# A change to a kernel

A Trainium2 kernel in raw Bass. Each change is traced through the code before it is run; then its result is given, and at the end why.

## The inputs

From the reference program:

~~~python
D_MODEL = 1024
BATCH = 1
SEQ = 512
DEPTH = 2
GRID_W = 64
CTX_LEN = 256
HEAD_DIM = 64
FOURIER_GROUPS = 4
FOURIER_GROUP_DIM = 64
FOURIER_WIDTH = FOURIER_GROUPS * FOURIER_GROUP_DIM
RET_HEADS = 4
RET_DK = 64
RET_DV = 64
RET_QK_WIDTH = RET_HEADS * RET_DK
RET_WIDTH = RET_HEADS * RET_DV
RET_CHUNK = 128
ATT_HEADS = 8
ATT_KV_HEADS = 2
ATT_GROUP = ATT_HEADS // ATT_KV_HEADS
ATT_WIDTH = ATT_HEADS * HEAD_DIM
ATT_KV_WIDTH = ATT_KV_HEADS * HEAD_DIM
WINDOW = 128
ATT_BLOCK = 128
KEY_SPAN = ATT_BLOCK + 2 * WINDOW
D_MIX = FOURIER_WIDTH + RET_WIDTH + ATT_WIDTH
D_FF = 2816
N_MOD = 9
ROPE_BASE = 10000.0
ROPE_AXIS_PAIRS = HEAD_DIM // 4
NORM_EPS = 1e-6
NEG_INF = -1e30
IN_SIZES = (FOURIER_WIDTH, RET_QK_WIDTH, RET_QK_WIDTH, RET_WIDTH, RET_WIDTH, ATT_WIDTH, ATT_KV_WIDTH, ATT_KV_WIDTH)
IN_OFFSETS = tuple(int(o) for o in np.cumsum(IN_SIZES)[:-1])
D_IN = int(sum(IN_SIZES))
kernel_name = 'hybrid_fourier_retention_swa_macaron_dit'
def setup_inputs(seed: int = 0) -> dict:
    key = jax.random.key(seed)
    ks = jax.random.split(key, 16)
    nrm = jax.random.normal
    f32 = jnp.float32
    x = nrm(ks[0], (BATCH, SEQ, D_MODEL), f32)
    c = nrm(ks[1], (BATCH, D_MODEL), f32)
    ctx = nrm(ks[2], (BATCH, CTX_LEN, D_MODEL), f32)
    c_ctx = nrm(ks[3], (D_MODEL,), f32)
    norm_w = 1.0 + 0.05 * nrm(ks[4], (DEPTH, 3, D_MODEL), f32)
    w_ada = nrm(ks[5], (DEPTH, D_MODEL, N_MOD * D_MODEL), f32) * (0.5 * D_MODEL ** -0.5)
    b_ada = 0.02 * nrm(ks[6], (DEPTH, N_MOD * D_MODEL), f32)
    ffn_w_in = nrm(ks[7], (DEPTH, 2, D_MODEL, 2 * D_FF), f32) * (D_MODEL ** -0.5)
    ffn_w_out = nrm(ks[8], (DEPTH, 2, D_FF, D_MODEL), f32) * (D_FF ** -0.5)
    w_in = nrm(ks[9], (DEPTH, D_MODEL, D_IN), f32) * (D_MODEL ** -0.5)
    w_o = nrm(ks[10], (DEPTH, D_MIX, D_MODEL), f32) * (D_MIX ** -0.5)
    base_logit = jnp.asarray(np.log(2.0 ** (5.0 + np.arange(RET_HEADS)) - 1.0).astype(np.float32))
    ret_decay = base_logit[None, None, :] + 0.1 * nrm(ks[11], (DEPTH, 2, RET_HEADS), f32)
    ret_gn_w = 1.0 + 0.05 * nrm(ks[12], (DEPTH, RET_WIDTH), f32)
    attn_sink = 0.5 * nrm(ks[13], (DEPTH, ATT_HEADS), f32)
    final_norm_w = 1.0 + 0.05 * nrm(ks[14], (D_MODEL,), f32)
    return {'x': x, 'c': c, 'ctx': ctx, 'c_ctx': c_ctx, 'norm_w': norm_w, 'w_ada': w_ada, 'b_ada': b_ada,
            'ffn_w_in': ffn_w_in, 'ffn_w_out': ffn_w_out, 'w_in': w_in, 'w_o': w_o, 'ret_decay': ret_decay,
            'ret_gn_w': ret_gn_w, 'attn_sink': attn_sink, 'final_norm_w': final_norm_w}
def setup_inputs(seed=0):
    import zlib
    import numpy as np
    out = dict(_drawn_inputs(seed))
    spreads = {}
    factors = {'ret_gn_w': 8.0, 'attn_sink': 44.893}
    for name, (base, spread) in spreads.items():
        noise = np.random.default_rng([zlib.crc32(name.encode()), seed]).standard_normal(out[name].shape)
        drawn = base * np.exp(spread * noise) if base else spread * noise
        out[name] = jnp.asarray(drawn.astype(out[name].dtype))
    for name, factor in factors.items():
        out[name] = (out[name] * factor).astype(out[name].dtype)
    return out
~~~

## The kernel

This version passes the check below. Parts that the changes do not touch are left out, as marked.

~~~python
import numpy as np
import concourse.bass as bass
from concourse import mybir
from contextlib import ExitStack
P = 128
D = 1024
KD = D // P
SEQ = 512
CTX = 256
TOK = SEQ + CTX
DEPTH = 2
DFF = 2816
HALF = DFF // P // 2
NMOD = 9
MT = NMOD * KD
# ... lines 16 to 22 left out
F_T, RQ_T, RK_T, RV_T, RG_T, AQ_T, AK_T, AV_T = 0, 2, 4, 6, 8, 10, 14, 15
# ... lines 24 to 60 left out
def transformer(nc, x, c, ctx_in, c_ctx, norm_w, w_ada, b_ada, ffn_w_in, ffn_w_out, w_in, w_o,
# ... lines 62 to 68 left out
    with ctx:
        def sem(name):
            return ctx.enter_context(nc.semaphore(name))
        sizes = dict(h=KD * TOK * 4, xhi=KD * TOK * 4, xlo=KD * TOK * 4, ahi=HALF * TOK * 4,
# ... lines 73 to 81 left out
        a0, x0, m0 = start["ahi"], start["xhi"], start["m"]
# ... lines 83 to 87 left out
        xhi = place("xhi", [P, KD, TOK], f32r, start["xhi"])
        xlo = place("xlo", [P, KD, TOK], f32r, start["xlo"])
# ... lines 90 to 96 left out
        rstd = place("rstd", [P, TOK], f32, m0)
        tnorm = place("tnorm", [P, 4, TOK], f32, m0 + TOK * 4)
# ... lines 99 to 113 left out
        ysum = [place(f"ysum{ft}", [P, TOK], f32, start["xlo"] + ft * TOK * 4) for ft in range(2)]
        ysin = [place(f"ysin{ft}", [P, TOK], f32, x0 + ft * TOK * 4) for ft in range(2)]
        vret = place("vret", [P, TOK // P, 2 * P], f32, m0)
        xlo0 = start["xlo"]
# ... lines 118 to 155 left out
        bias = sb("bias", [P, DEPTH * MT])
# ... lines 157 to 159 left out
        mod = sb("mod", [P, DEPTH * MT, 2])
        acol = sb("acol", [P, KD, 2])
# ... lines 162 to 209 left out
        s_r = sem("rstd_ready")
        s_t = sem("scaled_ready")
        s_xh = sem("xhi_ready")
        s_xn = sem("xn_ready")
        s_coef = sem("coef_ready")
# ... lines 215 to 266 left out
        phases = []
        for l in range(DEPTH):
            for kind, m in (("ffn", 3 * l), ("mix", 3 * l + 1), ("ffn", 3 * l + 2)):
                if kind == "ffn":
                    for hf in range(2):
                        phases.append(("in", l, m, hf, 2 * HALF, KD))
                        phases.append(("out", l, m, hf, KD, HALF))
                else:
                    phases.append(("win", l, m, 0, WIN_TILES, KD))
                    phases.append(("wo", l, m, 0, KD, KD))
        def dmas(kind, j):
            return 3 if kind == "wo" else 2 if kind == "win" and AQ_T <= 2 * j < AK_T else 1
        first, pair, loads = [], 0, 0
        for ph in phases:
            first.append((pair, loads))
            pair += ph[4] // 2
            loads += sum(dmas(ph[0], j) for j in range(ph[4] // 2))
        def pair0(i):
            return first[i][0]
        def read_value(i, j):
            return j + (pair0(i) + 2)
        def raw_value(i, j):
            kind = phases[i][0]
            if kind == "win":
                return 16 * (first[i][1] + sum(dmas(kind, a) for a in range(j + 1)))
            return j * (16 * dmas(kind, 0)) + 16 * (first[i][1] + dmas(kind, 0))
        def tokens(i):
            kind, l, m = phases[i][:3]
            return SEQ if l == DEPTH - 1 and (kind == "wo" or m == NS - 1) else TOK
        def h_value(m, k):
            if m == 0:
                return 1
            i = max(i for i, ph in enumerate(phases) if ph[2] == m - 1)
            return read_value(i, k // 2)
        def next_norm(i):
            kind, l, m, hf = phases[i][:4]
            return m + 1 if (kind == "wo" or (kind == "out" and hf)) and m + 1 < NS else None
        def norm_tokens(m):
            return SEQ if m == NS - 1 else TOK
        def norm_parts(m):
            cut = SEQ if norm_tokens(m) == TOK else SEQ // 2
            return [(0, cut), (cut, norm_tokens(m))]
        def acc_count(m, part, n):
            base = 2 if m == 0 else (KD + 2) + (KD + 4) * (m - 1) + 2
            return base + n + 1 + (2 * part if m and n >= KD - 2 else 0)
        def sq_count(m, part, n):
            base = 0 if m == 0 else KD + (KD + 2) * (m - 1)
            return base + n + 1 + (2 * part if m and n >= KD - 2 else 0)
        def coef_count(m, k):
            return k // 2 + 1 if m == 0 else KD // 2 + m
        def xn_count(m, part, k):
# ... lines 318 to 323 stand in the diff
            skip = 1 if kind == "in" and hf == 0 else 0
            count = {"in": in_steps, "out": out_steps}.get(kind, 0)
            b += 2 * (in_steps if kind == "out" else 0) - 2 * skip
            runs, at = [], 0
            if skip:
                runs, at = [(0, 1, None, l)], 1
            while at < min(count + skip, n):
                layer = (b + 2 * at) // MT
                end = min(count + skip, n, ((layer + 1) * MT - b) // 2)
                runs.append((at, end, b, layer))
                at = end
            if at < n:
                runs.append((at, n, None, l))
            return runs
        def sum_value(t, i):
            return i * ADA_TILES + ADA_TILES // 2 * (t - ADA_FIRST)
        ret_blocks = TOK // P
        def att_units(l):
            blocks = range(TOK // P if l < DEPTH - 1 else SEQ // P)
            return [(n, t, s) for t in range(GROUP) for n in blocks for s in range(KV_HEADS)]
        def pair_units(l):
            return len(att_units(l)) // GROUP
        turn_order = [4, 5, 0, 3, 1, 2]
        fwd, bwd = [4, 5, 0, 1, 2, 3], [5, 4, 3, 2, 1, 0]
        def ret_turns(l):
            order = [4, 5, 1, 2, 0, 3] if l < DEPTH - 1 else [1, 2, 0, 3]
            return [(p, tt) for p in range(RH // 2) for tt in order]
        def cross_count(l, tt):
            step = max(fwd.index(tt), bwd.index(tt))
            return 2 * step if l < DEPTH - 1 else 2 * (step - 1)
        def local_keys(n):
            if n >= SEQ // P:
                return 0, 0
            lo, hi = max(n - 1, 0), min(n + 1, SEQ // P - 1)
            return lo, hi - lo + 1
# ... lines 359 to 362 left out
        def _(sp):
            for l in range(DEPTH):
                sp.dma_start(rows[0:MT, l, :], b_ada[l].rearrange("(r q) -> r q", q=P)).then_inc(s_rows, 16)
# ... lines 366 to 375 left out
            def load_ada(t, i, layer):
                c0 = (t - layer * MT) * P
# ... lines 378 to 385 left out
            def load_unit(i, s, j, src, wait):
                if wait is not None:
                    sp.wait_ge(s_w[s], wait)
                if phases[i][0] == "wo":
# ... lines 390 to 392 left out
                else:
                    sp.dma_start(raw[:, s, 0:phases[i][5]], src).then_inc(s_raw[s], 16)
            def ffn_in_src(l, m, col):
                return ffn_w_in[l, m % 3 // 2][:, col].rearrange("(k p) n -> p k n", p=P)
            for i, (kind, l, m, hf, units, kt) in enumerate(phases):
                j0 = pair0(i)
                if kind == "in":
# ... lines 400 to 406 left out
                elif kind == "out":
# ... lines 408 to 414 left out
                if kind in ("in", "out"):
                    for a, e, b, layer in ada_runs(i, units // 2):
# ... lines 417 to 431 left out
                        if kind == "in" and hf == 0 and a == 0:
                            load_step(0, b, layer)
                            continue
                        if kind == "in" and hf == 0 and a == 1 and b is not None:
                            load_step(1, None, layer)
                            sp.wait_ge(s_xn, xn_count(m, 1, KD - 1))
# ... lines 438 to 441 left out
                elif kind == "win":
                    for n in range(WIN_TILES):
                        if n == 4:
                            sp.wait_ge(s_xn, xn_count(m, 1, KD - 1))
# ... lines 446 to 476 left out
        def _(pool):
# ... lines 478 to 480 left out
            def low(out, src, high):
                return nc.gpsimd.tensor_tensor(out, src, high.bitcast(f32), ALU.subtract)
            for l in range(DEPTH):
# ... lines 484 to 493 left out
                for v in range(KV_HEADS):
                    own = slice(HD * v, HD * v + HD)
                    pool.wait_ge(s_kh[l], 2 * v + 2)
                    for half in range(2):
                        low(ak_lo[v][HD * half:HD * half + HD, :], z[own, AK_T, :], ak_hi[v][own, :]
                            ).then_inc(s_kl[l], 1)
                for t in range(GROUP):
                    for v in range(KV_HEADS):
# ... lines 502 to 504 left out
                        low(st[oth, 0:tq], z[own, AQ_T + t, 0:tq], st[own, 0:tq]).then_inc(s_ql[l], 1)
        @blk.tensor
        def _(pe):
            def split_product(s, kt, i, hi, lo, t, before):
                parts = [(0, SEQ)] + ([(SEQ, TOK)] if t == TOK else [])
                last = None
                for k in range(kt):
                    if before is not None:
                        before(k)
                    for n, (w, v) in enumerate(((whi, hi), (whi, lo), (wlo, hi))):
                        for p0, p1 in parts:
                            last = nc.tensor.matmul(pg[s][:, p0:p1], w[:, s, k], v[:, k, p0:p1],
                                                    start=(k == 0 and n == 0), stop=(k == kt - 1 and n == 2))
                last.then_inc(s_unit[s], 1)
            def unit(i, s, j, hi, lo, t, before=None):
                pe.wait_ge(s_w[s], j + (pair0(i) + 1))
                pe.wait_ge(s_free[s], read_value(i, j - 1))
                split_product(s, phases[i][5], i, hi, lo, t, before)
# ... lines 523 to 531 left out
            for r, n in enumerate((MT, MT, 68)):
# ... lines 533 to 560 left out
            def square_sums(m, part_):
                p0, p1 = norm_parts(m)[part_]
                pe.wait_ge(s_acc, acc_count(m, part_, KD - 1))
                nc.tensor.matmul(pn[:, 512 * part_:512 * part_ + p1 - p0], ones[:, :], rstd[:, p0:p1],
                                 start=True, stop=True).then_inc(s_ss, 1)
            def part_product(s, k, kt, hi, lo, p0, p1, c0):
                for n, (w, v) in enumerate(((whi, hi), (whi, lo), (wlo, hi))):
                    last = nc.tensor.matmul(pg[s][:, c0:c0 + p1 - p0], w[:, s, k], v[:, k, p0:p1],
                                            start=(k == 0 and n == 0), stop=(k == kt - 1 and n == 2))
                return last
            def last_pair(i, hi, lo):
                m, kt, j = next_norm(i), phases[i][5], phases[i][4] // 2 - 1
                for part_, (p0, p1) in enumerate(norm_parts(m)):
                    for s in range(2):
# ... lines 575 to 577 left out
                        for k in range(kt):
                            last = part_product(s, k, kt, hi, lo, p0, p1, 512 * part_)
# ... lines 580 to 582 left out
            def first_pair(i, t):
                m = phases[i][2]
                parts = norm_parts(m) if t == norm_tokens(m) else norm_parts(m)[0:1]
# ... lines 586 to 592 left out
                for part_, (p0, p1) in enumerate(parts):
# ... lines 594 to 601 left out
                    for s, k in order:
# ... lines 603 to 605 left out
                        if s == 0:
                            pe.wait_ge(s_xn, xn_count(m, part_, k))
                        last = part_product(s, k, KD, xhi, xlo, p0, p1, p0)
# ... lines 609 to 619 left out
            def mix(i, l):
# ... lines 621 to 700 left out
                def variance(p):
# ... lines 702 to 704 left out
                    for p0, p1 in [(0, SEQ)] + ([(SEQ, TOK)] if tq == TOK else []):
                        last = nc.tensor.matmul(pn[:, p0:p1], block, osq[:, p, p0:p1], start=True, stop=True)
# ... lines 707 to 789 left out
            for i, (kind, l, m, hf, units, kt) in enumerate(phases):
                t = tokens(i)
                if kind == "in":
                    for a, e, b, _ in ada_runs(i, units // 2):
# ... lines 794 to 798 left out
                        with pe.Fori(a, e) as f:
                            unit(i, 0, f, xhi, xlo, t)
                            unit(i, 1, f, xhi, xlo, t)
                            if b is not None:
                                ada_fold(b, f)
                elif kind == "out":
# ... lines 805 to 813 left out
                elif kind == "win":
                    first_pair(i, win_tokens(l, 0))
                    runs, n = [], 2
                    while n < WIN_TILES:
                        e = n
                        while e < WIN_TILES and win_tokens(l, e) == win_tokens(l, n):
                            e += 2
                        runs.append((n // 2, e // 2, win_tokens(l, n)))
                        n = e
                    for b, e, tw in runs:
                        if tw == TOK:
                            pe.wait_ge(s_xn, xn_count(m, 1, KD - 1))
                        with pe.Fori(b, e) as j:
                            unit(i, 0, j, xhi, xlo, tw)
                            unit(i, 1, j, xhi, xlo, tw)
                    mix(i, l)
                else:
                    pe.wait_ge(s_y[l], y_count(l))
                    with pe.Fori(0, units // 2 - 1) as j:
                        unit(i, 0, j, xhi, xlo, t)
                        unit(i, 1, j, xhi, xlo, t)
                    last_pair(i, xhi, xlo)
# ... lines 836 to 842 left out
        def _(act):
# ... lines 844 to 848 left out
            def split_hi(i, s, j, after=None):
# ... lines 850 to 852 left out
                nk = phases[i][5]
# ... lines 854 to 861 left out
            def square_part(i, part_, s):
                m = next_norm(i)
                p0, p1 = norm_parts(m)[part_]
# ... lines 865 to 867 left out
                else:
                    act.wait_ge(s_free[s], read_value(i, phases[i][4] // 2 - 1))
                nc.scalar.activation(xfull[:, s, p0:p1], h[:, KD - 2 + s, p0:p1], ACT.Square).then_inc(s_sq, 1)
# ... lines 871 to 889 left out
                act.wait_ge(s_ada_first, q + 1)
                nc.scalar.copy(part_first[:, q * 512:(q + 1) * 512], pa[0]).then_inc(s_part0[0], 1)
            copy_first(0)
            def decays():
                act.wait_ge(s_lgd, 1)
                link(nc.scalar.activation(lgt[:, 1], lgt[:, 0], ACT.Exp, scale=-1.0))
                nc.scalar.activation(lgt[:, 2], lgt[:, 1], ACT.Ln, bias=1.0).then_inc(s_lg, 1)
            def norm(i, m):
                def root(part_):
                    p0, p1 = norm_parts(m)[part_]
                    act.wait_ge(s_ss, 2 * m + part_ + 1)
                    link(nc.scalar.activation(rstd[:, p0:p1], pn[:, 512 * part_:512 * part_ + p1 - p0], ACT.Ln,
                                              bias=eps[:, :], scale=1.0 / D))
                    nc.scalar.activation(rstd[:, p0:p1], rstd[:, p0:p1], ACT.Exp, scale=-0.5).then_inc(s_r, 1)
                def shift_hi(part_, k):
                    p0, p1 = norm_parts(m)[part_]
                    v = 1 if p0 >= SEQ else 0
                    act.wait_ge(s_t, xn_count(m, part_, k))
                    nc.scalar.activation(xhi[:, k, p0:p1], tnorm[:, k % 4, p0:p1], ACT.Identity,
                                         bias=mod[:, shift + k, v:v + 1]).then_inc(s_xh, 1)
                shift = m // 3 * MT + m % 3 * 3 * KD
                nc.scalar.preload_act_table_set("natural_log_exp_and_others")
                root(0)
                if m:
                    split_hi(i + 1, 0, 0)
                shift_hi(0, 0)
                if m:
                    square_part(i, 1, 0)
                shift_hi(0, 1)
                if m:
                    split_hi(i + 1, 1, 0)
                    square_part(i, 1, 1)
                for k in range(2, KD):
                    if m == 0 and k == 2:
                        copy_first(2)
# ... lines 925 to 932 stand in the diff
                nt = TOK // P if l < DEPTH - 1 else SEQ // P
                tq = nt * P
                def query_copies(hd):
                    b = hd % 2
                    for half in range(2):
                        last = nc.scalar.copy(qd[hd][HD * half:HD * half + HD, 0:tq],
                                              z[HD * b:HD * b + HD, RQ_T + hd // 2, 0:tq])
                    last.then_inc(s_qc[l], 1)
                def att_keys_hi():
                    for v in range(KV_HEADS):
                        for half in range(2):
                            nc.scalar.copy(ak_hi[v][HD * half:HD * half + HD, :], z[HD * v:HD * v + HD, AK_T, :]
                                           ).then_inc(s_kh[l], 1)
                def att_queries_hi(t, v):
                    own = slice(HD * v, HD * v + HD)
                    nc.scalar.copy(aq_st[t % 2][v][own, 0:tq], z[own, AQ_T + t, 0:tq]).then_inc(s_qh[l], 1)
                def squares(p):
                    act.wait_ge(s_pv[l], nt * (p + 1))
                    nc.scalar.activation(osq[:, p, 0:tq], (pg[0], p67)[p][:, 0:tq], ACT.Square).then_inc(s_osq[l], 1)
                def ret_rstd(p):
                    act.wait_ge(s_var[l], p + 1)
                    link(nc.scalar.activation(osq[:, p, 0:tq], pn[:, 0:tq], ACT.Ln, bias=eps[:, :]))
                    nc.scalar.activation(osq[:, p, 0:tq], osq[:, p, 0:tq], ACT.Exp, scale=-0.5).then_inc(s_rr[l], 1)
                act.wait_ge(s_zr[l], len(ROPE_TILES))
                act.wait_ge(s_unit[1], pair0(i) + WIN_TILES // 2)
                nc.scalar.preload_act_table_set("natural_log_exp_and_others")
                for tt in range(0, nt, 2):
                    act.wait_ge(s_f1[l], tt + 1)
                    length = SEQ if tt < SEQ // P else CTX
                    nc.scalar.mul(pq[:, tt], pa[0], float((length * HD) ** -0.5)).then_inc(s_pq[l][0], 1)
                for dr in range(2):
                    b = (2 * l + dr) * RH
                    nc.scalar.activation(kdec[:, :, dr], lg[:, b:b + RH], ACT.Exp, scale=kpos[:, dr:dr + 1])
                nc.scalar.activation(sdk[:, :], lgq[:, l], ACT.Exp, scale=float(P)).then_inc(s_kd, 1)
                for hd in range(RH):
                    nc.scalar.activation(qdt[:, hd], qpos, ACT.Exp, scale=lgq[:, l, hd:hd + 1])
# ... lines 969 to 973 left out
                for ft in range(2):
# ... lines 975 to 979 left out
                    nc.scalar.copy(xhi[:, ft, 0:tq], ysum[ft][:, 0:tq]).then_inc(s_yhi[l], 1)
# ... lines 981 to 992 left out
                for q in range(len(units) + 4):
                    if q < len(units):
# ... lines 995 to 1003 left out
                        nc.scalar.activation(esink[:, b], sink[:, hd:hd + 1], ACT.Exp, bias=negm[:, b])
                        nc.scalar.activation(prob[:, q % 2, 0:w], pg[q % 2][:, TOK - w:TOK], ACT.Exp,
                                             bias=negm[:, b], accum_out=den[:, b]).then_inc(s_p[l], 1)
# ... lines 1007 to 1014 left out
                    if q >= 4 and q % 2 == 0:
# ... lines 1016 to 1018 left out
                        nc.scalar.copy(xhi[:, 4 + t, n * P:(n + 1) * P], pa[pr % 2][:, P:2 * P]).then_inc(s_yhi[l], 1)
# ... lines 1020 to 1025 left out
            for i, (kind, l, m, hf, units, kt) in enumerate(phases):
                t = tokens(i)
                j0 = pair0(i)
                more = i + 1 < len(phases)
                if kind in ("in", "win") and hf == 0:
                    norm(i - 1, m)
                if kind == "in":
# ... lines 1033 to 1040 left out
                        split_hi(nxt, 0, jn)
                        split_hi(nxt, 1, jn)
                    for a, e, b, _ in ada_runs(i, HALF):
                        if a == 0:
                            step(0, i, 1, b)
                            a = 1
                            if a == e:
                                continue
                        with act.Fori(a, e if e < HALF else HALF - 1) as f:
                            step(f, i, f + 1, b)
                    step(HALF - 1, i + 1, 0, b)
                elif kind in ("out", "wo"):
                    def step(j, nxt, jn, b):
                        for s in range(2):
                            if nxt < len(phases):
                                split_hi(nxt, s, jn)
                            if next_norm(i) is not None:
                                square(next_norm(i), j * 2 + s, s, read_value(i, j))
                    for a, e, b, _ in ada_runs(i, units // 2 - 1):
                        with act.Fori(a, e) as j:
                            step(j, i, j + 1, b)
                    if next_norm(i) is None:
                        step(units // 2 - 1, i + 1, 0, None)
                    else:
                        square_part(i, 0, 0)
                        square_part(i, 0, 1)
                else:
                    for n in range(WIN_TILES):
                        s, tw = n % 2, win_tokens(l, n)
                        act.wait_ge(s_unit[s], j0 + n // 2 + 1)
                        if RG_T <= n < AQ_T:
                            nc.scalar.activation(z[:, n, 0:tw], pg[s][:, 0:tw], ACT.Silu).then_inc(s_free[s], 1)
                        else:
                            scaled = RK_T <= n < RV_T or AQ_T <= n < AK_T
                            nc.scalar.mul(z[:, n, 0:tw], pg[s][:, 0:tw], HD ** -0.5 if scaled else 1.0
# ... lines 1076 to 1081 stand in the diff
                act.wait_ge(s_fT, tt + 1)
                b = slice(tt, tt + 1)
                link(nc.scalar.activation(junk[:, :], pfin[tt][:, :], ACT.Square, accum_out=fstat[:, b]))
                link(nc.scalar.activation(fstat[:, b], fstat[:, b], ACT.Ln, bias=eps[:, :], scale=1.0 / D))
                nc.scalar.activation(fstat[:, b], fstat[:, b], ACT.Exp, scale=-0.5).then_inc(s_fs, 1)
        @blk.vector
        def _(dve):
            chain = [0]
            def mark(ins):
                chain[0] += 1
                ins.then_inc(s_dv, 1)
                return chain[0]
            def link(ins):
                dve.wait_ge(s_dv, mark(ins))
            def split_lo(i, s, j):
                dve.wait_ge(s_whi[s], j + (pair0(i) + 1))
                nk = phases[i][5]
                nc.vector.tensor_sub(wlo[:, s, 0:nk], raw[:, s, 0:nk], whi[:, s, 0:nk].bitcast(f32)
                                     ).then_inc(s_w[s], 1)
            def clear_squares(m):
                nc.vector.memset(rstd[:, 0:norm_tokens(m)], 0.0).then_inc(s_acc, 2)
            def sum_squares(m, k, s):
                t = norm_tokens(m)
                dve.wait_ge(s_sq, k + sq_count(m, 0, 0))
                dve.wait_ge(s_acc, k + (acc_count(m, 0, 0) - 1))
                nc.vector.tensor_tensor(rstd[:, 0:t], rstd[:, 0:t], xfull[:, s, 0:t], ALU.add).then_inc(s_acc, 1)
            dve.wait_ge(s_rowsT, 1)
            nc.vector.tensor_copy(bias[:, 0:MT], pn[:, 0:MT])
            nc.vector.tensor_copy(bias[:, MT:2 * MT], pn[:, P:P + MT])
            nc.vector.tensor_copy(vecs[:, 0:68], pn[:, 2 * P:2 * P + 68]).then_inc(s_cols, 1)
            dve.wait_ge(s_cols, 1)
            nc.vector.tensor_copy(ident_r[:, :], ident)
            nc.vector.tensor_copy(window_r[:, :, :], window_sb[:, :].rearrange("p (a k) -> p a k", a=2))
            clear_squares(0)
            for tt in range(1, TOK // P, 2):
# ... lines 1117 to 1126 left out
            def read_first(q):
                dve.wait_ge(s_fold0, q + 1)
                for g in range(2):
                    c = slice(g * KD + 2 * q, g * KD + 2 * q + 2)
                    nc.vector.tensor_tensor(mod[:, c], pa[q % 2][:, 4 * g:4 * g + 4].rearrange("p (t v) -> p t v", v=2),
                                            bias[:, c].unsqueeze(2).broadcast_to([P, 2, 2]), ALU.add
# ... lines 1133 to 1135 left out
                nc.vector.scalar_tensor_tensor(acol[:, k], mod[:, KD + 2 * q:KD + 2 * q + 2], 1.0,
                                               vecs[:, k].unsqueeze(2).broadcast_to([P, 2, 2]),
                                               ALU.add, ALU.mult).then_inc(s_coef, 1)
            def decays():
                dve.wait_ge(s_vec, 16 * 3)
                link(nc.vector.tensor_scalar(lgt[:, 1], lg[:, :], -1.0, None, ALU.mult))
# ... lines 1142 to 1144 left out
                link(nc.vector.tensor_scalar(lgt[:, 0], lgt[:, 1], 1.0, -1.0, ALU.add, ALU.add))
                link(nc.vector.tensor_scalar(nlg[:, :], lgt[:, 0], 0.0, None, ALU.is_equal))
                link(nc.vector.tensor_tensor(lgt[:, 0], lgt[:, 0], nlg[:, :], ALU.add))
                link(nc.vector.tensor_tensor(lgt[:, 2], lgt[:, 2], nlg[:, :], ALU.add))
                link(nc.vector.reciprocal(lgt[:, 0], lgt[:, 0]))
                link(nc.vector.tensor_tensor(lgt[:, 2], lgt[:, 2], lgt[:, 0], ALU.mult))
                link(nc.vector.tensor_tensor(lgt[:, 2], lgt[:, 2], lgt[:, 1], ALU.mult))
                link(nc.vector.scalar_tensor_tensor(lg[:, :], lg[:, :], 0.0, lgt[:, 2], ALU.min, ALU.subtract))
                link(nc.vector.tensor_scalar(nlg[:, :], lg[:, :], -1.0, None, ALU.mult))
# ... lines 1154 to 1157 left out
            def sum_ada(t, i, q):
                dve.wait_ge(s_ada[q], i * 32 + (16 * (t - ADA_FIRST) + 32))
                for a in range(ADA_TILES // ADA_PIECES):
                    n = q * (ADA_TILES // ADA_PIECES) + a
                    if n == 0:
                        dve.wait_ge(s_fold, i + (t - ADA_FIRST) // 2)
                        ins = nc.vector.tensor_scalar(part[:, :], ada[q][:, a], cond2[:, 0:1], None, ALU.mult)
                    else:
                        dve.wait_ge(s_sum, sum_value(t, i) + n)
                        ins = nc.vector.scalar_tensor_tensor(part[:, :], ada[q][:, a], cond2[:, n:n + 1], part[:, :],
                                                             ALU.mult, ALU.add)
                    ins.then_inc(s_sum, 1)
            def read_mod(t, i):
                dve.wait_ge(s_fold, i + ((t - ADA_FIRST) // 2 + 1))
                nc.vector.tensor_tensor(mod[:, ds(i * 2 + t, 2)], pa[1][:, 0:4].rearrange("p (t v) -> p t v", v=2),
                                        bias[:, ds(i * 2 + t, 2)].unsqueeze(2).broadcast_to([P, 2, 2]), ALU.add
                                        ).then_inc(s_mod, 1)
            def coefficients(m):
                b = m // 3 * MT + (m % 3 * 3 + 1) * KD
                dve.wait_ge(s_mod, (b + KD) // 2)
                nc.vector.scalar_tensor_tensor(acol[:, :, :], mod[:, b:b + KD], 1.0,
                                               vecs[:, m * KD:(m + 1) * KD].unsqueeze(2).broadcast_to([P, KD, 2]),
                                               ALU.add, ALU.mult).then_inc(s_coef, 1)
            def gates(m):
                b = m // 3 * MT + (m % 3 * 3 + 2) * KD
                dve.wait_ge(s_mod, (b + KD) // 2)
                link(nc.vector.tensor_scalar(gcol[:, :, :], mod[:, b:b + KD], 1.0 if m % 3 == 1 else 0.5, None,
                                             ALU.mult))
            def add_part(i, part_, s):
                m = next_norm(i)
                p0, p1 = norm_parts(m)[part_]
                n, v = KD - 2 + s, 1 if p0 >= SEQ else 0
                if part_:
                    dve.wait_ge(s_unit[s], pair0(i) + phases[i][4] // 2)
                else:
                    dve.wait_ge(s_early, 2 * (m - 1) + s + 1)
                nc.vector.scalar_tensor_tensor(h[:, n, p0:p1], pg[s][:, 512 * part_:512 * part_ + p1 - p0],
                                               gcol[:, n, v:v + 1], h[:, n, p0:p1], ALU.mult, ALU.add
                                               ).then_inc(s_free[s] if part_ else s_h0, 1)
            def sum_part(m, part_, s):
                p0, p1 = norm_parts(m)[part_]
                dve.wait_ge(s_sq, sq_count(m, part_, KD - 2 + s))
# ... lines 1200 to 1223 stand in the diff
                if m:
                    split_lo(i + 1, 0, 0)
                scaled(0, 2)
                low(0, 1)
                if m:
                    sum_part(m, 1, 0)
                    add_part(i, 1, 1)
                    split_lo(i + 1, 1, 0)
                    sum_part(m, 1, 1)
                for k in range(2, KD):
                    if k + 1 < KD:
                        if m == 0 and k == 3:
                            read_first(2)
                        if m == 0 and k == 4:
                            copy_first(3)
                        if m == 0 and k == 5:
# ... lines 1240 to 1250 stand in the diff
                dve.wait_ge(s_unit[s], j + (pair0(i) + 1))
                t = tokens(i)
                col = slice(n, n + 1) if isinstance(n, int) else ds(n, 1)
                for v, (p0, p1) in enumerate([(0, SEQ)] + ([(SEQ, TOK)] if t == TOK else [])):
                    hv = h[:, col, p0:p1].rearrange("p o t -> p (o t)")
                    last = nc.vector.scalar_tensor_tensor(hv, pg[s][:, p0:p1], gcol[:, col, v:v + 1].rearrange(
                        "p o v -> p (o v)"), hv, ALU.mult, ALU.add)
                last.then_inc(s_free[s], 1)
            def y_low(l, k, src, p0, p1, hi_count):
                dve.wait_ge(s_yhi[l], hi_count)
                nc.vector.tensor_sub(xlo[:, k, p0:p1], src, xhi[:, k, p0:p1].bitcast(f32)).then_inc(s_y[l], 1)
            def mix(i, l):
                nt = TOK // P if l < DEPTH - 1 else SEQ // P
                tq = nt * P
                def y_halves(ft):
                    dve.wait_ge(s_sc, 2 * l + ft + 1)
                    src, sn = (pn, pg[0])[ft], ysin[ft]
                    for at, n, c0 in [(0, SEQ, 0)] + ([(SEQ, CTX, HALF_F)] if tq == TOK else []):
                        n2 = n // 2
                        nc.vector.tensor_tensor(ysum[ft][:, at:at + n2 + 1], src[:, c0:c0 + n2 + 1],
                                                sn[:, c0:c0 + n2 + 1], ALU.add)
                        last = nc.vector.tensor_tensor(ysum[ft][:, at + n - 1:at + n2:-1],
                                                       src[:, c0 + 1:c0 + n2], sn[:, c0 + 1:c0 + n2],
                                                       ALU.subtract)
                    last.then_inc(s_yc, 1)
                def decay_args():
                    for hd in range(RH):
                        b = (2 * l + 1) * RH + hd
                        done = mark(nc.vector.tensor_scalar(dec[:, hd], dist_sb[:, :], nlg[:, b:b + 1], None, ALU.mult))
                    dve.wait_ge(s_dv, done)
                    for hd in range(RH):
                        b = 2 * l * RH + hd
                        last = nc.vector.scalar_tensor_tensor(dec[:, hd], dist_sb[:, :], lg[:, b:b + 1], dec[:, hd],
                                                              ALU.mult, ALU.min)
                    last.then_inc(s_da, 1)
                def query_decay(hd):
                    dve.wait_ge(s_qc[l], hd + 1)
                    q = qd[hd][:, 0:tq].rearrange("p (c t) -> p c t", t=P)
                    nc.vector.tensor_tensor(q, q, qdt[:, hd].unsqueeze(1).broadcast_to([P, nt, P]), ALU.mult
                                            ).then_inc(s_qd[l], 1)
                def decay_table():
                    dve.wait_ge(s_de, l + 1)
                    nc.vector.tensor_tensor(dec[:, :, :], dec[:, :, :],
                                            ident.unsqueeze(1).broadcast_to([P, RH, P]), ALU.add).then_inc(s_dr, 1)
                def block_copies(a):
# ... lines 1296 to 1301 left out
                    nc.vector.tensor_tensor(kdk[:, tt], kT.unsqueeze(2).broadcast_to([P, RH, 2, HD]),
                                            kdec[:, :, :].unsqueeze(3).broadcast_to([P, RH, 2, HD]), ALU.mult
                                            ).then_inc(s_v[l], 1)
                def next_state(s):
                    new = state[:, s]
                    kv = pn[:, s % 2 * 512:s % 2 * 512 + 256]
                    if s:
                        dve.wait_ge(s_st[l], s)
                        old = state[:, s - 1].rearrange("p (h d) -> p h d", h=RH)
                        link(nc.vector.tensor_tensor(stmp[:, :].rearrange("p (h d) -> p h d", h=RH), old,
                                                     sdk[:, :].unsqueeze(2).broadcast_to([P, RH, HD]), ALU.mult))
                    dve.wait_ge(s_kv[l], s + 1)
                    if s:
                        nc.vector.tensor_tensor(new, kv, stmp[:, :], ALU.add).then_inc(s_st[l], 1)
# ... lines 1316 to 1318 left out
                def decayed(r):
# ... lines 1320 to 1324 left out
                    nc.vector.tensor_tensor(sdec[r % 4][:, :, :], src, dec[:, 2 * p:2 * p + 2], ALU.mult
                                            ).then_inc(s_sd[l], 1)
                for tt in range(1, nt, 2):
                    dve.wait_ge(s_f1[l], tt + 1)
                    length = SEQ if tt < SEQ // P else CTX
                    nc.vector.tensor_scalar(pq[:, tt], pa[1], float((length * HD) ** -0.5), None, ALU.mult
# ... lines 1331 to 1341 left out
                def ret_post(p, stage):
                    o = osq[:, p, 0:tq]
                    if stage == 0:
                        dve.wait_ge(s_rr[l], p + 1)
                        link(nc.vector.tensor_tensor(o, (pg[0], p67)[p][:, 0:tq], o, ALU.mult))
                    elif stage == 1:
                        link(nc.vector.scalar_tensor_tensor(o, o, vecs[:, 64 + 2 * l + p:65 + 2 * l + p],
                                                            z[:, RG_T + p, 0:tq], ALU.mult, ALU.mult))
                    elif stage == 2:
                        link(nc.vector.tensor_copy(xhi[:, 2 + p, 0:tq], o))
                    else:
                        nc.vector.tensor_sub(xlo[:, 2 + p, 0:tq], o, xhi[:, 2 + p, 0:tq].bitcast(f32)
# ... lines 1354 to 1372 left out
                for q in range(-1, len(units) + 3):
# ... lines 1374 to 1384 left out
                    if pr is not None:
                        dve.wait_ge(s_p[l], 2 * pr + 2)
                        p = slice(pr % 2 * 2, pr % 2 * 2 + 2)
                        nc.vector.tensor_tensor(rden[:, p], den[:, p], esink[:, p], ALU.add).then_inc(s_den[l], 1)
                    if q + 1 < len(units):
                        dve.wait_ge(s_dv, max_done)
                        nc.vector.tensor_scalar(negm[:, b], mx[:, b], sink[:, hd:hd + 1], -1.0, ALU.max, ALU.mult
# ... lines 1392 to 1401 left out
                    if pr is not None:
                        dve.wait_ge(s_av[l], 2 * pr + 2)
                        dve.wait_ge(s_dv, rden_done)
                        nc.vector.tensor_tensor(otok[:, pr % 2].rearrange("p (s f) -> p s f", s=2),
                                                pa[pr % 2][:, 0:P].rearrange("p (s f) -> p s f", s=2),
                                                rden[:, p].unsqueeze(2).broadcast_to([P, 2, HD]), ALU.mult
# ... lines 1408 to 1416 left out
            for i, (kind, l, m, hf, units, kt) in enumerate(phases):
                t = tokens(i)
                j0 = pair0(i)
                more = i + 1 < len(phases)
                if kind in ("in", "win") and hf == 0:
                    norm(i - 1, m)
                if kind == "in":
                    def step(f, nxt, jn, b):
# ... lines 1425 to 1436 left out
                        nc.vector.tensor_tensor(gate[:, 0:t], gate[:, 0:t], pg[1][:, 0:t], ALU.mult
# ... lines 1438 to 1454 left out
                elif kind in ("out", "wo"):
# ... lines 1456 to 1458 left out
                    if kind == "wo":
                        gates(m)
                    for a, e, b, _ in ada_runs(i, units // 2 - 1):
                        with dve.Fori(a, e) as j:
                            for s in range(2):
                                if b is not None:
                                    sum_ada(b, j, 2 * s)
                                    sum_ada(b, j, 2 * s + 1)
                                add_branch(i, s, j, j * 2 + s)
                                split_lo(i, s, j + 1)
                                if nn is not None:
                                    sum_squares(nn, j * 2 + s, s)
                            if b is not None:
                                read_mod(b, j)
                    if nn is None:
                        for s in range(2):
                            add_branch(i, s, units // 2 - 1, units - 2 + s)
                            if more:
                                split_lo(i + 1, s, 0)
                    else:
                        coefficients(nn)
                        for s in range(2):
                            add_part(i, 0, s)
                            sum_part(nn, 0, s)
                        add_part(i, 1, 0)
                else:
                    for n in range(WIN_TILES):
                        s = n % 2
                        if n in ROPE_TILES:
                            dve.wait_ge(s_free[s], read_value(i, n // 2))
                            if n == ROPE_TILES[0]:
                                dve.wait_ge(s_rope[l], 16)
                            else:
                                dve.wait_ge(s_zr[l], ROPE_TILES.index(n))
                            zn = z[:, n, 0:SEQ]
                            link(nc.vector.stream_shuffle(swapped[:, :], zn, [(a + 16) % 32 for a in range(32)]))
                            link(nc.vector.tensor_tensor(zn, zn, rope_sb[:, 0], ALU.mult))
                            link(nc.vector.tensor_tensor(swapped[:, :], swapped[:, :], rope_sb[:, 1], ALU.mult))
# ... lines 1497 to 1502 stand in the diff
                dve.wait_ge(s_fs, tt + 1)
                if tt >= 2:
                    dve.wait_ge(s_out[tt % 2], 16)
                nc.vector.scalar_tensor_tensor(osb[:, tt % 2], pfin[tt][:, :], fstat[:, tt:tt + 1],
                                               wfin[:, :], ALU.mult, ALU.mult).then_inc(s_fo, 1)
INPUTS = ['x', 'c', 'ctx', 'c_ctx', 'norm_w', 'w_ada', 'b_ada', 'ffn_w_in', 'ffn_w_out', 'w_in', 'w_o',
          'ret_decay', 'ret_gn_w', 'attn_sink', 'final_norm_w']
def kernel(**inputs):
    import concourse.bacc as bacc
    from concourse.bass_utils import run_bass_kernel_spmd
    nc = bacc.Bacc("TRN2", target_bir_lowering=False, num_devices=1)
    arrays, args = {}, []
    tables = constants()
    for name in INPUTS + list(tables):
        a = np.ascontiguousarray(inputs[name] if name in inputs else tables[name])
        arrays[f"in_{name}"] = a
        args.append(nc.dram_tensor(f"in_{name}", a.shape, mybir.dt.from_np(a.dtype), kind="ExternalInput").ap())
    shape = (1, SEQ, D)
    args.append(nc.dram_tensor("out_h", shape, mybir.dt.float32, kind="ExternalOutput").ap())
    transformer(nc, *args)
    return run_bass_kernel_spmd(nc, [arrays], core_ids=[0]).results[0]["out_h"]
~~~

## The check

Each version is built for the chip and then run in the instruction-level simulator with its race detector on. The run must end, and the outputs must be finite and agree with the reference within bounds. A version can fail by a data race, a semaphore race, a deadlock, NaN or inf, wrong values, a read of memory that it has not written, or a refusal by the build. The simulator fills memory that was never written with NaN and refuses most reads of bytes that still belong to an earlier tile. The race detector takes semaphore waits and drains, with what follows from them, as order. Queue order serves between TensorE's matmuls and transposes, except in the row-tile case below; on another engine it does not order a compute instruction's write after an earlier compute instruction's read, whatever the distance. It also counts as data races, when nothing orders them, two engines on one PSUM bank and 32-partition quadrant, reads included; two matmuls from different row tiles of one tiling mode into one bank and quadrant; and two Pool instructions in which different Q7 cores both read or both write the same 16 partitions, the cores being counted from each operand's start partition. A wait on an engine's compute instruction covers its earlier compute instructions. Most reads of SBUF or PSUM bytes last written under another tensor's name are refused, padding included.

## Change 1, to the kernel above

~~~diff
--- before.py
+++ after.py
@@ -318,6 +318,9 @@
             return KD * (2 * m + part) + k + 1
         def win_tokens(l, n):
             return TOK if l < DEPTH - 1 or n in (4, 5, 6, 7, 14, 15) else SEQ
+        def late_context(i):
+            kind, l = phases[i][:2]
+            return kind == "win" and win_tokens(l, 0) < TOK
         def ada_runs(i, n):
             kind, l, m, hf = phases[i][:4]
             b, in_steps, out_steps = ADA_STEPS.get((l, m % 3 // 2, hf), (0, 0, 0))
@@ -925,8 +928,16 @@
                     shift_hi(0, k)
                     if k == 5:
                         root(1)
+                if not late_context(i + 1):
+                    for k in range(KD):
+                        shift_hi(1, k)
+            def norm_context(m):
+                shift = m // 3 * MT + m % 3 * 3 * KD
+                p0, p1 = norm_parts(m)[1]
                 for k in range(KD):
-                    shift_hi(1, k)
+                    act.wait_ge(s_t, xn_count(m, 1, k))
+                    nc.scalar.activation(xhi[:, k, p0:p1], tnorm[:, k % 4, p0:p1], ACT.Identity,
+                                         bias=mod[:, shift + k, 1:2]).then_inc(s_xh, 1)
                 if m == 0:
                     decays()
             def mix(i, l):
@@ -1076,6 +1087,8 @@
                                           ).then_inc(s_free[s], 1)
                         nxt, jn = (i, n // 2 + 1) if n + 2 < WIN_TILES else (i + 1, 0)
                         split_hi(nxt, s, jn)
+                        if n == 1 and late_context(i):
+                            norm_context(m)
                     mix(i, l)
             nc.scalar.preload_act_table_set("natural_log_exp_and_others")
             for tt in range(SEQ // P):
@@ -1200,24 +1213,33 @@
                 dve.wait_ge(s_acc, acc_count(m, part_, KD - 2 + s) - 1)
                 nc.vector.tensor_tensor(rstd[:, p0:p1], rstd[:, p0:p1], xfull[:, s, p0:p1], ALU.add
                                         ).then_inc(s_acc, 1)
+            def norm_scaled(m, part_, k):
+                p0, p1 = norm_parts(m)[part_]
+                v = 1 if p0 >= SEQ else 0
+                dve.wait_ge(s_r, 2 * m + part_ + 1)
+                dve.wait_ge(s_coef, coef_count(m, k))
+                if k >= 4:
+                    dve.wait_ge(s_xn, xn_count(m, part_, k - 4))
+                nc.vector.scalar_tensor_tensor(tnorm[:, k % 4, p0:p1], h[:, k, p0:p1], acol[:, k, v:v + 1],
+                                               rstd[:, p0:p1], ALU.mult, ALU.mult).then_inc(s_t, 1)
+            def norm_low(m, part_, k):
+                p0, p1 = norm_parts(m)[part_]
+                v, shift = 1 if p0 >= SEQ else 0, m // 3 * MT + m % 3 * 3 * KD
+                dve.wait_ge(s_xh, xn_count(m, part_, k))
+                nc.vector.scalar_tensor_tensor(xlo[:, k, p0:p1], tnorm[:, k % 4, p0:p1],
+                                               mod[:, shift + k, v:v + 1], xhi[:, k, p0:p1].bitcast(f32),
+                                               ALU.add, ALU.subtract).then_inc(s_xn, 1)
+            def norm_context(m):
+                norm_scaled(m, 1, 0)
+                for k in range(KD):
+                    if k + 1 < KD:
+                        norm_scaled(m, 1, k + 1)
+                    norm_low(m, 1, k)
             def norm(i, m):
-                shift = m // 3 * MT + m % 3 * 3 * KD
                 def scaled(part_, k):
-                    p0, p1 = norm_parts(m)[part_]
-                    v = 1 if p0 >= SEQ else 0
-                    dve.wait_ge(s_r, 2 * m + part_ + 1)
-                    dve.wait_ge(s_coef, coef_count(m, k))
-                    if k >= 4:
-                        dve.wait_ge(s_xn, xn_count(m, part_, k - 4))
-                    nc.vector.scalar_tensor_tensor(tnorm[:, k % 4, p0:p1], h[:, k, p0:p1], acol[:, k, v:v + 1],
-                                                   rstd[:, p0:p1], ALU.mult, ALU.mult).then_inc(s_t, 1)
+                    norm_scaled(m, part_, k)
                 def low(part_, k):
-                    p0, p1 = norm_parts(m)[part_]
-                    v = 1 if p0 >= SEQ else 0
-                    dve.wait_ge(s_xh, xn_count(m, part_, k))
-                    nc.vector.scalar_tensor_tensor(xlo[:, k, p0:p1], tnorm[:, k % 4, p0:p1],
-                                                   mod[:, shift + k, v:v + 1], xhi[:, k, p0:p1].bitcast(f32),
-                                                   ALU.add, ALU.subtract).then_inc(s_xn, 1)
+                    norm_low(m, part_, k)
                 scaled(0, 0)
                 scaled(0, 1)
                 low(0, 0)
@@ -1240,11 +1262,8 @@
                             read_first(3)
                         scaled(0, k + 1)
                     low(0, k)
-                scaled(1, 0)
-                for k in range(KD):
-                    if k + 1 < KD:
-                        scaled(1, k + 1)
-                    low(1, k)
+                if not late_context(i + 1):
+                    norm_context(m)
                 if m == 0:
                     decays()
             def add_branch(i, s, j, n):
@@ -1497,6 +1516,8 @@
                             nc.vector.tensor_tensor(zn, zn, swapped[:, :], ALU.add).then_inc(s_zr[l], 1)
                         nxt, jn = (i, n // 2 + 1) if n + 2 < WIN_TILES else (i + 1, 0)
                         split_lo(nxt, s, jn)
+                        if n == 1 and late_context(i):
+                            norm_context(m)
                     mix(i, l)
             dve.wait_ge(s_wf, 16)
             for tt in range(SEQ // P):
~~~

### Trace

1. The diff, in order.
 - Shared helpers: `late_context(i)` is new; it is true for a "win" phase whose tile 0 is SEQ wide.
 - ScalarE `norm`: the part-1 `shift_hi` loop becomes conditional. A new `norm_context(m)` is defined after it, touching `xhi`, `tnorm`, `mod`, `s_t`, `s_xh`.
 - ScalarE win loop: `norm_context(m)` is called after n == 1 if late.
 - VectorE: `scaled` and `low` are lifted to `norm_scaled` and `norm_low`, with a `norm_context(m)` over part 1; `tnorm`, `xlo`, `s_t`, `s_xn` are touched.
 - VectorE `norm`: the part-1 loop becomes a conditional call.
 - VectorE win loop: the same call after n == 1.

2. Where is `late_context` true? `phases` has ten entries per layer: four for ffn, win, wo, four for ffn. For l=0, `win_tokens(0, 0)` is TOK=768, so it is false. For l=1, `win_tokens(1, 0)` is SEQ=512, so it is true at index 14, m=4. It is false for every "in". `norm` is called as `norm(i - 1, m)`, so its inner `i + 1` is the current phase; at m=0 that is `phases[0]`, kind "in". The index is right, and exactly one norm, m=4, defers its context part.

3. Do the deferred counts still agree? `xn_count(4, 1, k)` = 8*(8+1)+k+1 = 73+k. Part 0 ends at 72. VectorE's `norm_context(4)` raises `s_t` from 72 to 80, starting with k=0 and k=1, then `norm_low` for k=0 waits `s_xh` >= 73. ScalarE waits `s_t` >= 73 and raises `s_xh` to 73. At k=4, `norm_scaled` waits `s_xn` >= 73, which `norm_low(4, 1, 0)` supplied two trips earlier. At k=7, all three counters finish at 80. This is the old sequence of increments, placed later; m=5 begins from 81. The counts close.

4. Could the projections starve or read too early? In layer 1, tiles 0 to 3 run at 512 columns. `first_pair(i, SEQ)` uses only `norm_parts(m)[0:1]`, columns 0 to 511. The next run is (1, 2, SEQ). The run starting at tile 4 has tw == TOK and first executes `pe.wait_ge(s_xn, xn_count(m, 1, KD - 1))`, that is 80. Context writes cover columns 512 to 767 of `xhi` and `xlo`, disjoint from those early reads.
 The weights of pair 1 are split on both engines by `split_hi(nxt, s, jn)` and `split_lo(nxt, s, jn)` before the new call, so TensorE can run pair 1. SP's wait at n == 4 also asks for 80, while pair 1's loads come before it. No cycle shows in the printed lines here.

5. Do the deferred reads still find their data? `rstd[:, 512:768]` comes from `root(1)`, still issued at k == 5 inside ScalarE's `norm`, and `norm_scaled` waits `s_r` >= 2*4+1+1 = 10. `h` and `acol` were ready earlier through their counts. `tnorm` slot 0, columns 512 to 767, is separate from the part-0 columns. Whether a rope load or another tensor shares those bytes is in left-out placement lines; nothing printed shows an overlap. All new ScalarE and VectorE operands are SBUF fp32 or f32r tiles used the same way as before, so they are legal.

6. What else sat beside the replaced ScalarE loop? After the change the text reads:
 `def norm_context(m):`
 `    shift = ...`
 `    p0, p1 = norm_parts(m)[1]`
 `    for k in range(KD): ...`
 `    if m == 0:`
 `        decays()`
 The last two lines are unchanged context, at the indentation of a function body. They formerly ended `norm`; the new `def` line now stands above them, so they belong to `norm_context`. By step 2, ScalarE's `norm_context` is called only with m=4. Its test m == 0 is never true, and `norm(-1, 0)` no longer calls `decays()`. In the printed ScalarE code there is no other call.

7. What did that call supply? ScalarE's `decays` does `act.wait_ge(s_lgd, 1)`, writes `lgt[:, 1]` by Exp, then `lgt[:, 2]` by Ln with `.then_inc(s_lg, 1)`. That is the sole printed increment of `s_lg`, and it never happens now.
 On VectorE the matching `if m == 0: decays()` stays inside `norm`, after the conditional `norm_context(m)`, so VectorE does run its half. It negates `lg` into `lgt[:, 1]`, goes through left-out lines 1142 to 1144, and then reads `lgt[:, 1]` and `lgt[:, 2]`. Those two fields are ScalarE's results.

8. Does VectorE block or read rubbish? The wait itself is not printed. The passing version needed VectorE's reads of `lgt[:, 1]` and `lgt[:, 2]` ordered after ScalarE's writes, and `s_lg` is the semaphore those writes raise. The Trainium skill (Architecture — The Big Picture) says engines run in parallel and synchronize only through semaphores. So a VectorE wait for `s_lg` >= 1 before `link(nc.vector.tensor_scalar(lgt[:, 0], lgt[:, 1], 1.0, -1.0, ...))` follows from the handshake. With no increment, that wait is never met.

9. How far does the stall spread? VectorE stops at the end of `norm(-1, 0)`, before phase 0's `step`, so `gate` products and further `s_w` and `s_free` increments stop. TensorE's `unit` waits `s_w[s]` and `s_free[s]`, and ScalarE waits on `s_unit`. SP waits on `s_w` before reusing raw slots. None of them can raise `s_lg`, and ScalarE has already passed the place of its `decays`. The stall is permanent, on every schedule.

10. Weighing. The deferred m=4 handshake is sound as printed, but execution never gets there. The captured `decays()` removes the only producer of `s_lg` at m=0, in the very first norm. Were no wait present, `lgt[:, 2]` would be read without ScalarE's write, which is the less likely form. The forecast is a hang on VectorE's wait for `s_lg` early in the kernel.

Verdict before the run: it deadlocks (chance of passing: 2 in 100).

### Result

The version deadlocked.

~~~text
DeadlockException: Deadlock detected!
simulate(): machine quiescent with 18 timeline(s) still parked — deadlock:
  core 0 I-1119: parked on SemWait { wait: SyncWait { sync_type: semaphore, id: 178, ant_name: Some("f2_done0"), wait_mode: sem_ge_imm, wait_value: Some(2), wait_reg: None }, receive_overhead_ns: 35 }
  core 0 I-14156: parked on SemWait { wait: SyncWait { sync_type: semaphore, id: 104, ant_name: Some("weights_ready0"), wait_mode: sem_ge_reg, wait_value: None, wait_reg: Some("SP_SP___fori_155_i_snap_158") }, receive_overhead_ns: 0 }
[cut]
~~~

## Trying a fix

Step 6 names the fault: `norm_context` captured ScalarE's `decays()`. I-14156, parked on `weights_ready0`, fits step 9's stall; I-1119, awaiting `f2_done0` >= 2, is likely also downstream. The message is cut before any `s_lg` waiter. The repair returns the call to `norm`.

~~~diff
--- before.py
+++ after.py
@@ -932,4 +932,6 @@
                     for k in range(KD):
                         shift_hi(1, k)
+                if m == 0:
+                    decays()
             def norm_context(m):
                 shift = m // 3 * MT + m % 3 * 3 * KD
@@ -939,6 +941,4 @@
                     nc.scalar.activation(xhi[:, k, p0:p1], tnorm[:, k % 4, p0:p1], ACT.Identity,
                                          bias=mod[:, shift + k, 1:2]).then_inc(s_xh, 1)
-                if m == 0:
-                    decays()
             def mix(i, l):
                 nt = TOK // P if l < DEPTH - 1 else SEQ // P
~~~

At m = 0 ScalarE again runs `decays()` after its context part, so `s_lg` is raised and VectorE's half can go on. The patch adds no new count. The risk is what the hang hid: at m = 4 the late `tnorm`, `xhi` and `xlo` writes could meet a rope load or a buffer placed in left-out lines. The printed waits for `s_xn` >= 80 guard the TOK-wide tiles and the later loads, so a pass is likely. Chance of passing: 87 in 100.

The patched version passed the check.

The pass bears out the repair on the check's schedule; the patched version was not run on a chip. The patch cures the fault: ScalarE's half of `decays()` is issued again at m = 0. It gives up nothing, since layer 1's "win" still defers its context part. The run does not show which buffers the left-out lines place beside `tnorm`, nor does it tie I-1119 to this stall; the try called that link likely.

## Why change 1 failed

The deciding rule comes from the code: a wait for a count needs an increment that is issued. Before the change the two lines closed ScalarE's `norm`, which runs with m = 0 in the first phase, so the `.then_inc(s_lg, 1)` was reached. The Trainium skill's overview says engines synchronize only through semaphores, so a chip would hang too (not run).

The trace in hindsight. The forecast was right. Step 6 decided it, by seeing which function body the unchanged `decays()` lines had joined; steps 7 to 9 carried it to the stall. One detail of step 3, "supplied two trips earlier", is off: `norm_scaled` for k=4 is issued in trip k=3 and `norm_low` for k=0 in trip 0, so three trips earlier; the wait value 73 stands. Step 8 rested on an unseen VectorE wait; the deadlock, and the pass once the two lines were moved, support it. Step 5 is also wrong that nothing printed shows an overlap: `vret` is placed at `m0` with 1536 fp32 elements per partition, so it covers the 768 of `rstd` at `m0` and the 768 of `tnorm` slot 0 after them. The overlap is safe only if the mix phase's accesses to `vret` are ordered after the deferred accesses to those bytes, and the lines that would order them are not all printed. Step 4 left a doubt on cycles over left-out lines. The patched version keeps the same deferral and passes, which settles both points for the check, not for a chip.

To carry over. When a new nested function is inserted near the end of an existing one in an engine block, check which body the unchanged trailing lines now belong to, and whether any semaphore increment they issue is still reached with the arguments the new function gets.
